# A change to a kernel

A Trainium2 kernel in Tile. Each change is traced through the code before it is run; then its result is given, and at the end why.

## The inputs

From the reference program:

~~~python
D_MODEL = 1024
BATCH = 1
SEQ = 1024
DEPTH = 2
N_MIXERS = 2
N_ATTN_LAYERS = (DEPTH + N_MIXERS - 1) // N_MIXERS
N_GMLP_LAYERS = DEPTH // N_MIXERS
HEAD_DIM = 64
N_HEADS = D_MODEL // HEAD_DIM
N_KV_HEADS = N_HEADS // 4
KV_GROUP = N_HEADS // N_KV_HEADS
Q_WIDTH = N_HEADS * HEAD_DIM
KV_WIDTH = N_KV_HEADS * HEAD_DIM
QKV_WIDTH = Q_WIDTH + 2 * KV_WIDTH
Q_BLOCK = 128
ROPE_THETA = 10000.0
ROPE_PAIRS_AXIS = HEAD_DIM // 4
GRID_W = 64
GMLP_FFN = 6 * D_MODEL
GMLP_HALF = GMLP_FFN // 2
GMLP_CHUNK = 128
GMLP_GROUPS = 16
GMLP_GROUP_WIDTH = GMLP_HALF // GMLP_GROUPS
MLP_HIDDEN = 4 * D_MODEL
N_MOD = 6
EPS = 1e-6
kernel_name = "hybrid_gqa_gmlp_adaln_encoder"
_drawn_inputs = setup_inputs
def setup_inputs(seed: int = 0) -> dict:
    key = jax.random.key(seed)
    ks = jax.random.split(key, 20)
    def nrm(k, shape, scale):
        return jax.random.normal(k, shape, jnp.float32) * scale
    return {
        "x": nrm(ks[0], (BATCH, SEQ, D_MODEL), 1.0),
        "c": nrm(ks[1], (BATCH, D_MODEL), 1.0),
        "ada_w": nrm(ks[2], (DEPTH, D_MODEL, N_MOD * D_MODEL), 0.5 * D_MODEL ** -0.5),
        "ada_b": nrm(ks[3], (DEPTH, N_MOD * D_MODEL), 0.01),
        "norm1_g": 1.0 + nrm(ks[4], (DEPTH, D_MODEL), 0.05),
        "norm2_g": 1.0 + nrm(ks[5], (DEPTH, D_MODEL), 0.05),
        "attn_w_qkv": nrm(ks[6], (N_ATTN_LAYERS, D_MODEL, QKV_WIDTH), D_MODEL ** -0.5),
        "attn_q_norm_g": 1.0 + nrm(ks[7], (N_ATTN_LAYERS, HEAD_DIM), 0.05),
        "attn_k_norm_g": 1.0 + nrm(ks[8], (N_ATTN_LAYERS, HEAD_DIM), 0.05),
        "attn_w_o": nrm(ks[9], (N_ATTN_LAYERS, Q_WIDTH, D_MODEL), Q_WIDTH ** -0.5),
        "gmlp_w_in": nrm(ks[10], (N_GMLP_LAYERS, D_MODEL, GMLP_FFN), D_MODEL ** -0.5),
        "gmlp_b_in": nrm(ks[11], (N_GMLP_LAYERS, GMLP_FFN), 0.01),
        "gmlp_ln_g": 1.0 + nrm(ks[12], (N_GMLP_LAYERS, GMLP_HALF), 0.05),
        "gmlp_ln_b": nrm(ks[13], (N_GMLP_LAYERS, GMLP_HALF), 0.01),
        "gmlp_w_s": nrm(ks[14], (N_GMLP_LAYERS, GMLP_GROUPS, GMLP_CHUNK, GMLP_CHUNK), GMLP_CHUNK ** -0.5),
        "gmlp_b_s": 1.0 + nrm(ks[15], (N_GMLP_LAYERS, GMLP_GROUPS, GMLP_CHUNK), 0.05),
        "gmlp_w_out": nrm(ks[16], (N_GMLP_LAYERS, GMLP_HALF, D_MODEL), GMLP_HALF ** -0.5),
        "mlp_w_in": nrm(ks[17], (DEPTH, D_MODEL, MLP_HIDDEN), D_MODEL ** -0.5),
        "mlp_w_out": nrm(ks[18], (DEPTH, MLP_HIDDEN, D_MODEL), MLP_HIDDEN ** -0.5),
    }
def setup_inputs(seed=0):
    import zlib
    import numpy as np
    out = dict(_drawn_inputs(seed))
    spreads = {}
    factors = {'norm1_g': 3.169,
     'attn_q_norm_g': 8.0,
     'attn_k_norm_g': 8.0,
     'gmlp_b_in': 8.0,
     'gmlp_ln_g': 5.684,
     'gmlp_ln_b': 48.039,
     'gmlp_b_s': 5.513}
    for name, (base, spread) in spreads.items():
        noise = np.random.default_rng([zlib.crc32(name.encode()), seed]).standard_normal(out[name].shape)
        drawn = base * np.exp(spread * noise) if base else spread * noise
        out[name] = __import__('jax').numpy.asarray(drawn.astype(out[name].dtype))
    for name, factor in factors.items():
        out[name] = (out[name] * factor).astype(out[name].dtype)
    return out
~~~

## The kernel

This version passes the check below.

~~~python
import math
from contextlib import ExitStack
import numpy as np
import concourse.bass as bass
import concourse.tile as tile
from concourse import mybir
from concourse._compat import with_exitstack
from concourse.masks import make_identity
F32 = mybir.dt.float32
F32R = mybir.dt.float32r
AF = mybir.ActivationFunctionType
ALU = mybir.AluOpType
AX = mybir.AxisListType
PSUM = bass.MemoryType.PSUM
P = 128
D = 1024
KT = 8
SEQ = 1024
HALF = 512
NH = 16
NKV = 4
HD = 64
EPS = 1e-6
CB = 512
INS = (
    "xT", "cond", "ada", "ada_b", "ng", "wqkv", "qkg", "wo", "wu", "wv", "bu", "bv",
    "lng", "lnb", "ws", "bs", "wgo", "wi", "wm", "rope", "sel",
)
@with_exitstack
def encoder_kernel(ctx: ExitStack, tc: tile.TileContext, t: dict, out: bass.AP):
    nc = tc.nc
    V, S, G, T = nc.vector, nc.scalar, nc.gpsimd, nc.tensor
    const = ctx.enter_context(tc.tile_pool(name="const", bufs=1))
    small = ctx.enter_context(tc.tile_pool(name="small", bufs=4))
    arena = ctx.enter_context(tc.tile_pool(name="arena", bufs=ARENA))
    uid = [0]
    def nm(s):
        uid[0] += 1
        return f"{s}_{uid[0]}"
    def pin(ins):
        tc.keep_in_program_order(ins)
    def slot(dt=F32, shape=(P, 512)):
        return arena.tile(list(shape), dt, tag="g", name=nm("g"))
    def f32(ap):
        return ap.bitcast(F32)
    ident = const.tile([P, P], F32, name="ident")
    make_identity(nc, ident)
    identr = const.tile([P, P], F32R, name="identr")
    V.tensor_copy(identr, ident)
    ones = const.tile([P, P], F32, name="ones")
    V.memset(ones, 1.0)
    epst = const.tile([P, 1], F32, name="epst")
    V.memset(epst, EPS)
    kv, kw = (2, CB), (KT, P)
    plan = [(("wo", m), kw) for _ in range(2) for m in range(KT)]
    def plan_mlp(l):
        p = [(("wi", l, m), kw) for _ in range(2) for m in range(4)]
        for b in range(1, 8):
            p += [(("wi", l, 4 * b), kw)]
            p += [(("wm", l, b - 1, mp), (2, 4, P)) for mp in range(4)]
            p += [(("wi", l, m), kw) for m in range(4 * b + 1, 4 * b + 4)]
        return p + [(("wm", l, 7, mp), (2, 4, P)) for _ in range(2) for mp in range(4)]
    plan += plan_mlp(0)
    for _ in range(2):
        plan += [(("wv", cb, kp), kv) for cb in range(6) for kp in range(4)]
        plan += [(("wu", ct), kw) for ct in range(4)]
        for b in range(6):
            if b < 5:
                plan += [(("wu", ct), kw) for ct in range(4 * b + 4, 4 * b + 8)]
            plan += [(("wgo", b, mp), (2, 4, P)) for mp in range(4)]
    plan += plan_mlp(1)
    issued = []
    def issue_w():
        key, shape = plan[len(issued)]
        raw = wpool.tile([P] + list(shape), F32, tag="wr", name=nm("wr"), bufs=RAW)
        src = t[key[0]]
        for i in key[1:]:
            src = src[i]
        nc.sync.dma_start(raw, src)
        hi = wpool.tile([P] + list(shape), F32R, tag="wh", name=nm("wh"))
        lo = wpool.tile([P] + list(shape), F32R, tag="wl", name=nm("wl"))
        S.copy(hi, raw)
        G.tensor_tensor(lo, raw, f32(hi), ALU.subtract)
        issued.append((key, hi, lo))
    used = [0]
    def load_w(*key):
        i = used[0]
        used[0] += 1
        while len(issued) < min(i + 1 + AHEAD, len(plan)):
            issue_w()
        k, hi, lo = issued[i]
        issued[i] = None
        assert k == key, (k, key)
        return hi, lo
    mod = const.tile([P, 2, 6, KT], F32, name="mod")
    adab = const.tile([P, 2, 6, KT], F32, name="adab")
    ng = const.tile([P, 2, 2, KT], F32, name="ng")
    amod = const.tile([P, 2, 2, KT], F32, name="amod")
    condb = const.tile([P, D], F32, name="condb")
    def mod_load(layer, j, k, rpool=None, pool_eng=False):
        raw = (rpool or wpool).tile([P, D], F32, tag="wr", name=nm("ada"), bufs=None if rpool else RAW)
        ld = nc.sync.dma_start(raw, t["ada"][layer, j * KT + k])
        if rpool is not qraw:
            pin(ld)
        acc = mod[:, layer, j, k : k + 1]
        if pool_eng:
            G.tensor_tensor(raw, raw, condb, ALU.mult)
            S.activation(raw, raw, AF.Identity, accum_out=acc)
            S.activation(acc, acc, AF.Identity, bias=adab[:, layer, j, k : k + 1])
        else:
            ins = V.scalar_tensor_tensor(raw, raw, 1.0, condb, ALU.mult, ALU.mult, accum_out=acc)
            if rpool is not qraw:
                pin(ins)
            V.tensor_tensor(acc, acc, adab[:, layer, j, k : k + 1], ALU.add)
    def mod_scale(layer, which, k):
        V.scalar_tensor_tensor(amod[:, layer, which, k : k + 1], mod[:, layer, 3 * which + 1, k : k + 1],
                               1.0, ng[:, layer, which, k : k + 1], ALU.add, ALU.mult)
    pending = [(0, j, k) for j in (2, 4, 3, 5) for k in range(KT)]
    pending += [(1, j, k) for j in (1, 0, 2, 4, 3, 5) for k in range(KT)]
    def mods(n, rpool=None, pool_eng=False):
        for _ in range(min(n, len(pending))):
            layer, j, k = pending.pop(0)
            mod_load(layer, j, k, rpool, pool_eng)
            if j in (1, 4):
                mod_scale(layer, j // 3, k)
    def rsqrt_small(ms, n):
        sd = small.tile([P, n], F32, tag="sd", name=nm("sd"))
        S.activation(sd, ms, AF.Sqrt)
        y = small.tile([P, n], F32, tag="y", name=nm("y"))
        V.reciprocal(y, sd)
        e = small.tile([P, n], F32, tag="e", name=nm("e"))
        V.tensor_tensor(e, y, y, ALU.mult)
        V.tensor_tensor(e, e, ms, ALU.mult)
        V.tensor_scalar(e, e, -0.5, 1.5, ALU.mult, ALU.add)
        r = small.tile([P, n], F32, tag="r", name=nm("r"))
        V.tensor_tensor(r, y, e, ALU.mult)
        return r
    class SquareSum:
        def __init__(self):
            self.acc = None
        def add(self, xk):
            sq = slot()
            S.activation(sq, xk, AF.Square)
            if self.acc is None:
                self.acc = sq
            else:
                V.tensor_tensor(self.acc, self.acc, sq, ALU.add)
    def norm_rstd(sqs, bank):
        acc = sqs.acc
        ps = bank("ss")[:, :4]
        for j in range(4):
            T.matmul(ps[:, j : j + 1], acc[:, j * P : (j + 1) * P], ones[:, 0:1], start=True, stop=True)
        ms = small.tile([P, 4], F32, tag="ms", name=nm("ms"))
        V.tensor_scalar(ms, ps, 1.0 / D, EPS, ALU.mult, ALU.add)
        r = rsqrt_small(ms, 4)
        dg = slot()
        for j in range(4):
            V.tensor_scalar_mul(dg[:, j * P : (j + 1) * P], ident, r[:, j : j + 1])
        ps = bank("rb")
        T.matmul(ps, ones, dg, start=True, stop=True)
        rb = slot()
        S.copy(rb, ps)
        return rb
    def norm_u(xk, layer, which, k, rb):
        u = slot()
        V.scalar_tensor_tensor(u, xk, amod[:, layer, which, k : k + 1], rb, ALU.mult, ALU.mult)
        return u
    def norm_hl(u, layer, which, k):
        sh = mod[:, layer, 3 * which, k : k + 1]
        hi = slot(F32R)
        S.activation(hi, u, AF.Identity, bias=sh)
        lo = slot(F32R)
        V.scalar_tensor_tensor(lo, u, sh, f32(hi), ALU.add, ALU.subtract)
        return hi, lo
    def norm_apply(xt, layer, which, rb):
        us, hs = [], []
        for k in range(KT + 1):
            if k < KT:
                us.append(norm_u(xt[k], layer, which, k, rb))
            if k:
                hs.append(norm_hl(us[k - 1], layer, which, k - 1))
        return hs
    def load_x(hf, k):
        x_ = slot()
        nc.sync.dma_start(x_, t["xT"][k * P : (k + 1) * P, hf * HALF : (hf + 1) * HALF])
        return x_
    p_x = ctx.enter_context(tc.tile_pool(name="p_x", bufs=4, space=PSUM))
    def bank_x(s, shape=(P, 512), dt=F32):
        return p_x.tile(list(shape), dt, tag="mm", name=nm(s))
    def bank_y(s, shape=(P, 512), dt=F32):
        return p_y.tile(list(shape), dt, tag="mm", name=nm(s))
    rowsum = const.tile([P, 8, NH], F32, name="rowsum")
    es_a = ctx.enter_context(ExitStack())
    ps_s = es_a.enter_context(tc.tile_pool(name="ps_s", bufs=2, space=PSUM))
    def bank_s(s, shape=(P, 512), dt=F32):
        return ps_s.tile([P, SEQ], dt, tag="s", name=nm(s))[: shape[0], : shape[1]]
    qn = {}
    kst = {}
    vt = {}
    deferred = []
    with ExitStack() as es:
        qraw = es.enter_context(tc.tile_pool(name="qraw", bufs=RAWQ))
        wqp = es.enter_context(tc.tile_pool(name="wqp", bufs=16))
        wq = {}
        def qkv_w(cb, kp, eng, keep=False):
            raw = qraw.tile([P, 2, CB], F32, tag="wr", name=nm("wr"), bufs=RAWQ)
            nc.sync.dma_start(raw, t["wqkv"][cb, kp])
            for i in range(2):
                if not keep:
                    hi, lo = slot(F32R), slot(F32R)
                else:
                    hi = wqp.tile([P, CB], F32R, tag="w", name=nm("wq"))
                    lo = wqp.tile([P, CB], F32R, tag="w", name=nm("wq"))
                S.copy(hi, raw[:, i])
                eng.tensor_tensor(lo, raw[:, i], f32(hi), ALU.subtract)
                wq[(cb, 2 * kp + i)] = (hi, lo)
        def qkv_mm(cb, kp, ps, hp):
            for i in range(2):
                k = 2 * kp + i
                wh, wl = wq[(cb, k)]
                for j in range(4):
                    hh = hp[k][0][:, j * P : (j + 1) * P]
                    hl = hp[k][1][:, j * P : (j + 1) * P]
                    T.matmul(ps[j], hh, wh, start=k == 0, stop=False)
                    T.matmul(ps[j], hh, wl, start=False, stop=False)
                    T.matmul(ps[j], hl, wh, start=False, stop=k == KT - 1)
        def banks(y):
            if not y:
                return [bank_x("qkv") for _ in range(4)]
            r = []
            for _ in range(2):
                b = ps_s.tile([P, SEQ], F32, tag="s", name=nm("qkv"))
                r += [b[:, :512], b[:, 512:]]
            return r
        def k_copies(ps):
            raws = []
            for jj in range(2):
                raw = slot()
                for i in range(2):
                    S.copy(raw[:, i * 256 : (i + 1) * 256], ps[2 * jj + i][:, :256])
                raws.append(raw)
            return raws
        def q_copies(ps):
            raws = []
            for j in range(4):
                raw = slot()
                S.copy(raw, ps[j])
                raws.append(raw)
            return raws
        def values(hf, ps):
            for j in range(4):
                v_ = slot(F32R)
                vv = v_.rearrange("p (g s d) -> p g s d", g=NKV, s=2)
                pv = ps[j][:, 256:].rearrange("p (g d) -> p g d", g=NKV)
                S.copy(vv[:, :, 0], pv)
                V.tensor_tensor(vv[:, :, 1], pv, f32(vv[:, :, 0]), ALU.subtract)
                vt[hf * 4 + j] = v_
        def heads(ap, nt=1):
            return ap.rearrange("p (t h d) -> p t h d", t=nt, d=HD)
        def qk_sums(src):
            ss = small.tile([P, len(src), 8], F32, tag="qss", name=nm("qss"))
            for j in range(len(src)):
                sq = slot()
                S.activation(sq, src[j], AF.Square)
                V.tensor_reduce(ss[:, j], sq.rearrange("p (h d) -> p h d", d=HD), AX.X, ALU.add)
            return ss
        def qk_rope(src, i, tt, nt=1):
            def tab(s, a, n):
                c = rt[i][s][:, tt * HD : (tt + nt) * HD].rearrange("p (t d) -> p t d", t=nt)[:, :, a : a + n]
                return c.unsqueeze(2).broadcast_to([P, nt, 8 // nt, n])
            dst, t2 = slot(), slot()
            xv, tv = heads(src, nt), heads(t2, nt)
            V.tensor_tensor(heads(dst, nt), xv, tab(0, 0, HD), ALU.mult)
            for a, b in ((0, 32), (32, 0)):
                V.tensor_tensor(tv[:, :, :, a : a + 32], xv[:, :, :, b : b + 32], tab(1, a, 32), ALU.mult)
            G.tensor_tensor(dst, dst, t2, ALU.add)
            return dst
        def qk_rstd(ss):
            ms = ss.rearrange("p a b -> p (a b)")
            V.tensor_scalar(ms, ms, 1.0 / HD, EPS, ALU.mult, ALU.add)
            return rsqrt_small(ms, ms.shape[1])
        def q_sums(src):
            return qk_rstd(qk_sums(src))
        def qk_scale(dst, r, j):
            h8 = dst.rearrange("p (h d) -> p h d", d=HD)
            G.tensor_tensor(h8, h8, r[:, j * 8 : (j + 1) * 8].unsqueeze(2).broadcast_to([P, 8, HD]), ALU.mult)
        def q_rope(hf, cb, src, r, js):
            for j in js:
                d = qk_rope(src[j], 0, hf * 4 + j)
                qk_scale(d, r, j)
                qn[(hf * 4 + j, cb - 1)] = d
        def k_rows(hf, src):
            kd = [qk_rope(src[j], 1, hf * 4 + 2 * j, 2) for j in range(2)]
            r = qk_rstd(qk_sums(src))
            for j in range(2):
                qk_scale(kd[j], r, j)
            return kd
        def k_split(kd):
            kk = []
            for j in range(4):
                kh, kl = slot(F32R), slot(F32R)
                src = heads(kd[j // 2], 2)[:, j % 2].unsqueeze(2).broadcast_to([P, NKV, 2, HD])
                hv = kh.rearrange("p (g s d) -> p g s d", g=NKV, s=2)
                S.copy(hv, src)
                V.tensor_tensor(kl.rearrange("p (g s d) -> p g s d", g=NKV, s=2), src, f32(hv), ALU.subtract)
                kk.append((kh, kl))
            return kk
        def kstacks(hf, kk, bank):
            for g in range(NKV):
                for s in range(2):
                    pt = bank("kt", dt=F32R)
                    for j in range(4):
                        T.transpose(pt[:, j * P : (j + 1) * P], kk[j][s][:, g * P : (g + 1) * P], identr)
                    d_ = slot(F32R)
                    S.copy(d_, f32(pt))
                    kst[(g, hf, s)] = d_
        xs = [load_x(0, k) for k in range(KT)]
        nc.sync.dma_start(condb, t["cond"].broadcast_to([P, D]))
        sq0, sq1 = SquareSum(), SquareSum()
        for k in range(KT):
            sq0.add(xs[k])
        S.activation(condb, condb, AF.Silu)
        for l in range(2):
            nc.sync.dma_start(adab[:, l], t["ada_b"][l])
            nc.sync.dma_start(ng[:, l], t["ng"][l])
        rb = norm_rstd(sq0, bank_x)
        hs = []
        def first_h(kp):
            us = []
            for k in (2 * kp, 2 * kp + 1):
                mod_load(0, 1, k, qraw)
                mod_scale(0, 0, k)
                mod_load(0, 0, k, qraw, True)
            for k in (2 * kp, 2 * kp + 1):
                us.append(norm_u(xs[k], 0, 0, k, rb))
            for i in range(2):
                hs.append(norm_hl(us[i], 0, 0, 2 * kp + i))
        rt = []
        def tables():
            cs = [slot(), slot()]
            nc.sync.dma_start(cs[0], t["rope"][0])
            nc.sync.dma_start(cs[1], t["rope"][1])
            gb = small.tile([P, 4 * HD], F32, tag="gb", name="gb", bufs=1)
            for i in range(2):
                for s in range(2):
                    nc.sync.dma_start(gb[:, (2 * i + s) * HD : (2 * i + s + 1) * HD],
                                      t["qkg"][i, s : s + 1].broadcast_to([P, HD]))
            for i in range(2):
                row = []
                for s in range(2):
                    r_ = slot()
                    g_ = gb[:, (2 * i + s) * HD : (2 * i + s + 1) * HD]
                    V.scalar_tensor_tensor(
                        r_.rearrange("p (a d) -> p a d", d=HD),
                        cs[s].rearrange("p (a d) -> p a d", d=HD),
                        0.125 if i == 0 else 1.0,
                        g_.unsqueeze(1).broadcast_to([P, 8, HD]), ALU.mult, ALU.mult)
                    row.append(r_)
                rt.append(row)
        pk, pq = banks(True), banks(False)
        for cb, kp in ((0, 0), (0, 1), (1, 0), (0, 2), (1, 1), (0, 3), (1, 2), (1, 3)):
            if cb == 0:
                first_h(kp)
            qkv_w(cb, kp, V if cb else G, cb == 0)
            if (cb, kp) == (1, 2):
                rk = k_copies(pk)
                values(0, pk)
                tables()
                qkv_w(2, 0, G)
            if (cb, kp) == (1, 3):
                kd = k_rows(0, rk)
            qkv_mm(cb, kp, pq if cb else pk, hs)
        xs1 = [load_x(1, k) for k in range(KT)]
        ps = banks(True)
        kk = k_split(kd)
        qkv_w(2, 1, G)
        qkv_mm(2, 0, ps, hs)
        r1 = q_copies(pq)
        rr = q_sums(r1)
        qkv_w(2, 2, G)
        qkv_mm(2, 1, ps, hs)
        q_rope(0, 1, r1, rr, (0, 1))
        for k in range(KT):
            sq1.add(xs1[k])
        qkv_w(2, 3, G)
        qkv_mm(2, 2, ps, hs)
        rb1 = norm_rstd(sq1, bank_x)
        q_rope(0, 1, r1, rr, (2, 3))
        hs1 = norm_apply(xs1, 0, 0, rb1)
        qkv_mm(2, 3, ps, hs)
        pk = banks(False)
        qkv_mm(0, 0, pk, hs1)
        qkv_mm(0, 1, pk, hs1)
        rr = q_sums(ps)
        qkv_mm(0, 2, pk, hs1)
        q_rope(0, 2, ps, rr, (0, 1, 2, 3))
        qkv_mm(0, 3, pk, hs1)
        rk = k_copies(pk)
        values(1, pk)
        pq = banks(True)
        qkv_w(2, 0, V, True)
        qkv_mm(1, 0, pq, hs1)
        kd = k_rows(1, rk)
        kstacks(0, kk, bank_x)
        qkv_w(2, 1, V, True)
        qkv_mm(1, 1, pq, hs1)
        kk = k_split(kd)
        qkv_mm(1, 2, pq, hs1)
        qkv_w(2, 2, V, True)
        kstacks(1, kk, bank_x)
        qkv_mm(1, 3, pq, hs1)
        qkv_w(2, 3, V, True)
        r1 = q_copies(pq)
        ps = banks(False)
        qkv_mm(2, 0, ps, hs1)
        rr = q_sums(r1)
        qkv_mm(2, 1, ps, hs1)
        q_rope(1, 1, r1, rr, (0, 1))
        qkv_mm(2, 2, ps, hs1)
        q_rope(1, 1, r1, rr, (2, 3))
        qkv_mm(2, 3, ps, hs1)
        r2 = q_copies(ps)
        rr2 = []
        deferred.append(lambda: rr2.append(q_sums(r2)))
        for j in range(4):
            deferred.append(lambda j=j: q_rope(1, 2, r2, rr2[0], (j,)))
        del hs, hs1, xs, xs1, rb, rb1, ps, pk, pq, rk, kk, kd, sq0, sq1, wq, r1
    wpool = ctx.enter_context(tc.tile_pool(name="wpool", bufs=3))
    x = [[None] * KT, [None] * KT]
    on = {}
    sel = []
    ot = {}
    rT = {}
    def load_sel():
        for i in range(2):
            raw, s_ = slot(F32, (32, 512)), slot(F32R, (32, 512))
            nc.sync.dma_start(raw, t["sel"][:, i * 512 : (i + 1) * 512])
            V.tensor_copy(s_, raw)
            sel.append(s_)
    def wo_sums(hf):
        ri = small.tile([P, 4, NH], F32, tag="ri", name=nm("ri"), bufs=1)
        V.reciprocal(ri, rowsum[:, 4 * hf : 4 * hf + 4])
        rs = small.tile([P, 4, 2, NH], F32R, tag="rs", name=nm("rs"), bufs=1)
        V.tensor_copy(rs[:, :, 0], ri)
        V.tensor_tensor(rs[:, :, 1], ri, f32(rs[:, :, 0]), ALU.subtract)
        pt = bank_x("rt", (32, 512), F32R)
        for j in range(4):
            T.transpose(pt[:, j * P : (j + 1) * P], rs[:, j].rearrange("p s h -> p (s h)"), identr)
        rT[hf] = slot(F32R, (32, 512))
        S.copy(rT[hf], f32(pt))
    def wo_prep(hf, dt):
        pb = bank_x("bc")
        T.matmul(pb, sel[dt // 4][:, (dt % 4) * P : (dt % 4 + 1) * P], rT[hf], start=True, stop=True)
        o_ = ot.pop((dt, hf))
        V.tensor_tensor(o_, o_, pb, ALU.mult)
        hi, lo = slot(F32R), slot(F32R)
        S.copy(hi, o_)
        V.tensor_tensor(lo, o_, f32(hi), ALU.subtract)
        on[(dt, hf)] = (hi, lo)
    def wo_mm(hf, m, bank, sq):
        wh, wl = load_w("wo", m)
        ps = bank("wo")
        for k in range(KT):
            hi, lo = on[(k, hf)]
            T.matmul(ps, wh[:, k], hi, start=k == 0, stop=False)
            T.matmul(ps, wh[:, k], lo, start=False, stop=False)
            T.matmul(ps, wl[:, k], hi, start=False, stop=k == KT - 1)
        V.scalar_tensor_tensor(x[hf][m], ps, mod[:, 0, 2, m : m + 1], x[hf][m], ALU.mult, ALU.add)
        sq.add(x[hf][m])
    sqA, sqB = SquareSum(), SquareSum()
    with ExitStack() as es:
        ppool = es.enter_context(tc.tile_pool(name="ppool", bufs=PBUFS))
        QE = [G.tensor_copy if QPOOL else S.copy]
        def q_stage(qq, g):
            qh = []
            for j in range(2):
                q_ = qn[(2 * qq + j, g // 2)]
                src = q_[:, (g % 2) * 256 : (g % 2) * 256 + 256].rearrange("p (h d) -> p h d", h=4)
                d_ = slot(F32R)
                dv = d_.rearrange("p (h s d) -> p h s d", h=4, s=2)
                QE[0](dv[:, :, 0], src)
                G.tensor_tensor(dv[:, :, 1], src, f32(dv[:, :, 0]), ALU.subtract)
                qh.append(d_)
            return qh
        def q_trans(qh, hp, qst):
            pt = bank_x("qt", dt=F32R)
            for h in range(2):
                for j in range(2):
                    pin(T.transpose(pt[:, (2 * h + j) * P : (2 * h + j + 1) * P],
                                    qh[j][:, (2 * hp + h) * P : (2 * hp + h + 1) * P], identr))
            d_ = slot(F32R)
            pin(S.copy(d_, f32(pt)))
            qst.append(d_)
        class Unit:
            pass
        def s_stage(u, j):
            ps = ps_s.tile([P, SEQ], F32, tag="s", name=nm("s"))
            lhs = u.qst[u.h4 // 2][:, ((u.h4 % 2) * 2 + j) * P : ((u.h4 % 2) * 2 + j + 1) * P]
            for sh in range(2):
                for s in range(2):
                    pin(T.matmul(ps[:, sh * 512 : (sh + 1) * 512], lhs, kst[(u.g, sh, s)],
                                 start=s == 0, stop=s == 1))
            mx = small.tile([P, 1], F32, tag="mx", name=nm("mx"))
            pin(V.tensor_reduce(mx, ps, AX.X, ALU.max, negate=True))
            u.s.append((ps, mx))
        def e_stage(u, j):
            ps, mx = u.s[j]
            p_ = ppool.tile([P, SEQ], F32, tag="p", name=nm("p"))
            pin(S.activation(p_, ps, AF.Exp, bias=mx,
                             accum_out=rowsum[:, 2 * u.qq + j, u.head : u.head + 1]))
            u.p.append(p_)
        def t_stage(u, sp):
            pt = bank_x("t")
            for s in range(2):
                for j in range(2):
                    pin(T.transpose(pt[:, (2 * s + j) * P : (2 * s + j + 1) * P],
                                    u.p[j][:, (2 * sp + s) * P : (2 * sp + s + 1) * P], ident))
            hi = slot(F32R)
            pin(S.copy(hi, pt))
            u.t.append((pt, hi))
        def h_stage(u, sp):
            pt, hi = u.t[sp]
            lo = slot(F32R)
            pin(V.tensor_tensor(lo, pt, f32(hi), ALU.subtract))
            u.pt.append((hi, lo))
        def v_stage(u, sp):
            if sp == 0:
                u.po = bank_x("o", (P, 256))
            hi, lo = u.pt[sp]
            for s in range(2):
                st = 2 * sp + s
                for part, src in ((0, hi), (1, lo)):
                    pin(T.matmul(u.po, vt[st][:, u.g * P : (u.g + 1) * P], src[:, s * 256 : (s + 1) * 256],
                                 start=st == 0 and part == 0, stop=st == 7 and part == 1))
            if sp < 3:
                return
            dt, hf = u.head // 2, u.qq // 2
            if (dt, hf) not in ot:
                ot[(dt, hf)] = slot()
            a = (u.head % 2) * 64
            b = 64 - a
            dst = ot[(dt, hf)][a : a + 64, (u.qq % 2) * 256 : (u.qq % 2) * 256 + 256]
            pin(S.copy(dst, u.po[b : b + 64]))
            u.fin = (dst, u.po[a : a + 64])
        def f_stage(u, _):
            dst, src = u.fin
            pin(V.tensor_tensor(dst, src, dst, ALU.add))
        stages = dict(s=s_stage, e=e_stage, t=t_stage, h=h_stage, v=v_stage, f=f_stage)
        units = []
        for qq in range(4):
            for g in range(NKV):
                for h4 in range(4):
                    u = Unit()
                    u.qq, u.g, u.h4, u.head = qq, g, h4, 4 * g + h4
                    u.s, u.p, u.t, u.pt = [], [], [], []
                    units.append(u)
        nu = len(units)
        qh = q_stage(0, 0)
        nxt = []
        q_trans(qh, 0, nxt)
        q_trans(qh, 1, nxt)
        for i in range(nu + 2):
            u0 = units[i] if i < nu else None
            u1 = units[i - 1] if 0 < i <= nu else None
            u2 = units[i - 2] if i > 1 else None
            if u0:
                if i % 4 == 0:
                    qst, nxt = nxt, []
                u0.qst = qst
            for op in ORDER.split():
                f, w, j = op[0], int(op[1]), int(op[2])
                if f == "m":
                    if deferred:
                        deferred.pop(0)()
                    elif WO_AT <= i < WO_AT + 10:
                        if i == WO_AT:
                            load_sel()
                        elif i == WO_AT + 1:
                            wo_sums(0)
                        else:
                            wo_prep(0, i - WO_AT - 2)
                    elif MODS and (i % MODS == 1 or i >= nu):
                        mods(1, None, MODP)
                elif f == "q":
                    if i % 4 == 1 and w == 0 and i + 3 < nu:
                        qh = q_stage(units[i + 3].qq, units[i + 3].g)
                    if i % 4 > 1 and w == 1 and i + 2 < nu:
                        q_trans(qh, i % 4 - 2, nxt)
                else:
                    u = (u0, u1, u2)[w]
                    if u:
                        stages[f](u, j)
            if i == nu - 1:
                x[0] = [load_x(0, k) for k in range(KT)]
            if i == nu:
                wo_mm(0, 0, bank_x, sqA)
        del qn, kst, vt
    es_a.close()
    p_y = ctx.enter_context(tc.tile_pool(name="p_y", bufs=4, space=PSUM))
    adar = ctx.enter_context(tc.tile_pool(name="adar", bufs=2))
    def mlp_evac(ps):
        r = slot()
        S.activation(r, ps, AF.Relu)
        hi, lo = slot(F32R), slot(F32R)
        S.activation(hi, r, AF.Square)
        V.tensor_tensor(r, r, r, ALU.mult)
        V.tensor_tensor(lo, r, f32(hi), ALU.subtract)
        return hi, lo
    def mlp_in(layer, m, hs, hid, halves):
        mods(2, adar)
        wh, wl = load_w("wi", layer, m)
        ps = {hf: bank_x("in") for hf in halves}
        for k in range(KT):
            for hf in halves:
                T.matmul(ps[hf], wh[:, k], hs[hf][k][0], start=k == 0, stop=False)
                T.matmul(ps[hf], wh[:, k], hs[hf][k][1], start=False, stop=False)
            for hf in halves:
                T.matmul(ps[hf], wl[:, k], hs[hf][k][0], start=False, stop=k == KT - 1)
        for hf in halves:
            hid[(m, hf)] = mlp_evac(ps[hf])
    def out_block(wsrc, g, hid, b, halves, done=None, hook=None):
        for mp in range(4):
            if hook and mp == 1:
                hook()
            wh, wl = load_w(*wsrc, b, mp)
            for i in range(2):
                m = 2 * mp + i
                ps = {hf: bank_y("out") for hf in halves}
                for kt in range(4):
                    for hf in halves:
                        hi, lo = hid[(4 * b + kt, hf)]
                        T.matmul(ps[hf], wh[:, i, kt], hi, start=kt == 0, stop=False)
                        T.matmul(ps[hf], wh[:, i, kt], lo, start=False, stop=False)
                    for hf in halves:
                        hi, lo = hid[(4 * b + kt, hf)]
                        T.matmul(ps[hf], wl[:, i, kt], hi, start=False, stop=kt == 3)
                for hf in halves:
                    V.scalar_tensor_tensor(x[hf][m], ps[hf], g[:, m : m + 1], x[hf][m], ALU.mult, ALU.add)
                    if done:
                        done(hf, m)
    def mlp(layer, hA, sqB, done, hook):
        hs = {0: hA}
        hid = {}
        for m in range(4):
            mlp_in(layer, m, hs, hid, (0,))
            if m == 0:
                hs[1] = norm_apply(x[1], layer, 1, norm_rstd(sqB, bank_y))
        for m in range(4):
            mlp_in(layer, m, hs, hid, (1,))
        for b in range(1, 8):
            mlp_in(layer, 4 * b, hs, hid, (0, 1))
            out_block(("wm", layer), mod[:, layer, 5], hid, b - 1, (0, 1))
            for m in range(4 * b + 1, 4 * b + 4):
                mlp_in(layer, m, hs, hid, (0, 1))
        out_block(("wm", layer), mod[:, layer, 5], hid, 7, (0,), done)
        out_block(("wm", layer), mod[:, layer, 5], hid, 7, (1,), done, hook)
    wo_sums(1)
    for m in range(1, KT):
        wo_prep(1, m - 1)
        if m == KT - 1:
            wo_prep(1, m)
        if m == 3:
            x[1] = [load_x(1, k) for k in range(KT)]
        wo_mm(0, m, bank_y, sqA)
        mods(WOM, adar)
    for m in range(KT):
        wo_mm(1, m, bank_y, sqB)
        if m == 1:
            hA = norm_apply(x[0], 0, 1, norm_rstd(sqA, bank_x))
    bu = const.tile([P, 24], F32, name="bu")
    lng = const.tile([P, 24], F32, name="lng")
    lnb = const.tile([P, 24], F32, name="lnb")
    nc.sync.dma_start(bu, t["bu"])
    nc.sync.dma_start(lng, t["lng"])
    nc.sync.dma_start(lnb, t["lnb"])
    sq = {0: SquareSum(), 1: SquareSum()}
    h1 = {}
    def add_sq(hf, m):
        sq[hf].add(x[hf][m])
    def norm_hook(hf, which, bank):
        def hook():
            h1[hf] = norm_apply(x[hf], 1, which, norm_rstd(sq[hf], bank))
            sq[hf] = SquareSum()
        return hook
    mlp(0, hA, sqB, add_sq, norm_hook(0, 0, bank_x))
    pieces = {}
    for ct in range(24):
        i, r = divmod(ct, 3)
        if r == 0:
            pieces[ct] = ((2 * i, 0, P),)
        elif r == 1:
            pieces[ct] = ((2 * i, 0, 64), (2 * i + 1, 64, 64))
        else:
            pieces[ct] = ((2 * i + 1, 0, P),)
    ws = []
    bt = [slot() for _ in range(6)]
    def gmlp_consts():
        for i in range(4):
            w_ = slot()
            nc.sync.dma_start(w_, t["ws"][:, i * 512 : (i + 1) * 512])
            ws.append(w_)
        for i in range(4):
            ps = bank_y("rs")
            T.matmul(ps, ones, ws[i], start=True, stop=True)
            bb = slot()
            nc.sync.dma_start(bb, t["bs"][:, i * 512 : (i + 1) * 512].broadcast_to([P, 512]))
            for ct in range(24):
                for g, a, n in pieces[ct]:
                    if g // 4 == i:
                        V.scalar_tensor_tensor(
                            bt[ct // 4][a : a + n, (ct % 4) * P : (ct % 4 + 1) * P],
                            ps[a : a + n, (g % 4) * P : (g % 4 + 1) * P], lnb[a : a + n, ct : ct + 1],
                            bb[a : a + n, (g % 4) * P : (g % 4 + 1) * P], ALU.mult, ALU.add)
    def gmlp_half(hf, hs, hook, early=None):
        st = small.tile([P, 4, 6, 6], F32, tag="st", name=nm("st"), bufs=2)
        vs = []
        for cb in range(6):
            ps = [(bank_x, bank_y)[cb % 2]("v") for _ in range(4)]
            if early and cb == 1:
                early()
            bvt = slot()
            nc.sync.dma_start(bvt, t["bv"][:, cb * CB : (cb + 1) * CB].broadcast_to([P, CB]))
            for kp in range(4):
                wh, wl = load_w("wv", cb, kp)
                for i in range(2):
                    k = 2 * kp + i
                    for j in range(4):
                        hh = hs[k][0][:, j * P : (j + 1) * P]
                        hl = hs[k][1][:, j * P : (j + 1) * P]
                        T.matmul(ps[j], hh, wh[:, i], start=k == 0, stop=False)
                        T.matmul(ps[j], hh, wl[:, i], start=False, stop=False)
                        T.matmul(ps[j], hl, wh[:, i], start=False, stop=k == KT - 1)
            row = []
            for j in range(4):
                v_ = slot()
                V.tensor_tensor(v_, ps[j], bvt, ALU.add)
                S.activation(v_, v_, AF.Gelu)
                V.bn_stats(st[:, j, cb], v_)
                row.append(v_)
            vs.append(row)
        mv = small.tile([P, 4, 2], F32, tag="mv", name=nm("mv"), bufs=2)
        for j in range(4):
            V.bn_aggr(mv[:, j], st[:, j].rearrange("p a b -> p (a b)"))
        ms = small.tile([P, 4], F32, tag="ms", name=nm("ms"))
        V.tensor_scalar(ms, mv[:, :, 1], EPS, None, ALU.add)
        r = rsqrt_small(ms, 4)
        nmr = small.tile([P, 4], F32, tag="nmr", name=nm("nmr"))
        V.scalar_tensor_tensor(nmr, mv[:, :, 0], -1.0, r, ALU.mult, ALU.mult)
        for cb in range(6):
            for j in range(4):
                V.tensor_scalar(vs[cb][j], vs[cb][j], r[:, j : j + 1], nmr[:, j : j + 1], ALU.mult, ALU.add)
        us = {}
        uv = {}
        def u_block(b):
            for ct in range(4 * b, 4 * b + 4):
                wh, wl = load_w("wu", ct)
                ps = bank_x("u")
                for k in range(KT):
                    T.matmul(ps, wh[:, k], hs[k][0], start=k == 0, stop=False)
                    T.matmul(ps, wh[:, k], hs[k][1], start=False, stop=False)
                    T.matmul(ps, wl[:, k], hs[k][0], start=False, stop=k == KT - 1)
                u_ = slot()
                S.activation(u_, ps, AF.Gelu, bias=bu[:, ct : ct + 1])
                us[ct] = u_
        def mix_block(b):
            for ct in range(4 * b, 4 * b + 4):
                ps = bank_x("mix")
                c0 = (ct % 4) * P
                for j in range(4):
                    for g, a, n in pieces[ct]:
                        T.matmul(ps[a : a + n, j * P : (j + 1) * P], vs[b][j][:, c0 + a : c0 + a + n],
                                 ws[g // 4][:, (g % 4) * P : (g % 4 + 1) * P], start=True, stop=True)
                w_ = slot()
                V.scalar_tensor_tensor(
                    w_.rearrange("p (n q) -> p n q", n=4), ps.rearrange("p (n q) -> p n q", n=4),
                    lng[:, ct : ct + 1],
                    bt[ct // 4][:, c0 : c0 + P].unsqueeze(1).broadcast_to([P, 4, P]), ALU.mult, ALU.add)
                V.tensor_tensor(w_, w_, us.pop(ct), ALU.mult)
                hi, lo = slot(F32R), slot(F32R)
                S.copy(hi, w_)
                V.tensor_tensor(lo, w_, f32(hi), ALU.subtract)
                uv[(ct, hf)] = (hi, lo)
        u_block(0)
        for b in range(6):
            mix_block(b)
            if b < 5:
                u_block(b + 1)
            if b == 4:
                hook()
            out_block(("wgo",), mod[:, 1, 2], uv, b, (hf,), add_sq if b == 5 else None)
    gmlp_half(0, h1[0], norm_hook(1, 0, bank_y), gmlp_consts)
    gmlp_half(1, h1[1], norm_hook(0, 1, bank_y))
    def store(hf, m):
        nc.sync.dma_start(out[m * P : (m + 1) * P, hf * HALF : (hf + 1) * HALF], x[hf][m])
    mlp(1, h1[0], sq[1], store, None)
ARENA = 73
PBUFS = 4
RAW = 2
RAWQ = 4
AHEAD = 1
DVE_LO = ()
WO_AT = 50
MODS = 6
WOM = 2
MODP = False
QPOOL = True
ORDER = "s00 t10 t11 h10 e00 s01 h11 m00 v20 v21 t12 e01 v22 v23 h12 t13 f20 q10 h13 q00"
def _pack(inp):
    a = {k: np.ascontiguousarray(v) for k, v in inp.items()}
    t = {}
    t["xT"] = a["x"][0].T
    t["cond"] = a["c"]
    t["ada"] = a["ada_w"].transpose(0, 2, 1).reshape(2, 48, P, D)
    t["ada_b"] = a["ada_b"].reshape(2, 6, KT, P).transpose(0, 3, 1, 2)
    t["ng"] = np.stack([a["norm1_g"], a["norm2_g"]], 1).reshape(2, 2, KT, P).transpose(0, 3, 1, 2)
    perm = np.concatenate([np.arange(0, HD, 2), np.arange(1, HD, 2)])
    hp = (np.arange(20)[:, None] * HD + perm[None]).reshape(-1)
    w = a["attn_w_qkv"][0]
    wq, wk, wv = w[:, hp[:1024]], w[:, hp[1024:1280]], w[:, 1280:]
    w = np.concatenate([wk, wv, wq], 1)
    t["wqkv"] = w.reshape(4, 2, P, 3, CB).transpose(3, 0, 2, 1, 4)
    sw = np.concatenate([perm[32:], perm[:32]])
    gq, gk = a["attn_q_norm_g"][0], a["attn_k_norm_g"][0]
    t["qkg"] = np.stack([np.stack([gq[perm], gq[sw]]), np.stack([gk[perm], gk[sw]])])
    t["wo"] = a["attn_w_o"][0].reshape(KT, P, KT, P).transpose(2, 1, 0, 3)
    gw = a["gmlp_w_in"][0]
    t["wu"] = gw[:, :3072].reshape(KT, P, 24, P).transpose(2, 1, 0, 3)
    t["wv"] = gw[:, 3072:].reshape(4, 2, P, 6, CB).transpose(3, 0, 2, 1, 4)
    t["bu"] = a["gmlp_b_in"][0, :3072].reshape(24, P).T
    t["bv"] = a["gmlp_b_in"][:, 3072:]
    t["lng"] = a["gmlp_ln_g"][0].reshape(24, P).T
    t["lnb"] = a["gmlp_ln_b"][0].reshape(24, P).T
    t["ws"] = a["gmlp_w_s"][0].transpose(2, 0, 1).reshape(P, 2048)
    t["bs"] = a["gmlp_b_s"].reshape(1, 2048)
    t["wgo"] = a["gmlp_w_out"][0].reshape(6, 4, P, 4, 2, P).transpose(0, 3, 2, 4, 1, 5)
    t["wi"] = a["mlp_w_in"].reshape(2, KT, P, 32, P).transpose(0, 3, 2, 1, 4)
    t["wm"] = a["mlp_w_out"].reshape(2, 8, 4, P, 4, 2, P).transpose(0, 1, 4, 3, 5, 2, 6)
    pos = np.arange(SEQ)
    row = (pos // 64 - 8).astype(np.float32)
    col = (pos % 64 - 32).astype(np.float32)
    inv = (10000.0 ** (-np.arange(16, dtype=np.float32) / np.float32(16))).astype(np.float32)
    ang = np.concatenate([row[:, None] * inv, col[:, None] * inv], -1).astype(np.float64)
    cos, sin = np.cos(ang), np.sin(ang)
    rope = np.stack([np.concatenate([cos, cos], -1), np.concatenate([-sin, sin], -1)]).astype(np.float32)
    t["rope"] = rope.reshape(2, 8, P, HD).transpose(0, 2, 1, 3).reshape(2, P, 512)
    sel = np.zeros((32, KT, P), np.float32)
    for dt in range(KT):
        for m in range(P):
            sel[2 * dt + m // 64, dt, m] = 1.0
            sel[16 + 2 * dt + m // 64, dt, m] = 1.0
    t["sel"] = sel.reshape(32, KT * P)
    return {k: np.ascontiguousarray(t[k]) for k in INS}
def kernel(**inputs):
    import concourse.bacc as _bacc
    from concourse.bass_utils import run_bass_kernel_spmd as _run
    t = _pack({k: np.asarray(v) for k, v in inputs.items()})
    nc = _bacc.Bacc("TRN2", target_bir_lowering=False, num_devices=1)
    arrays, aps = {}, {}
    for k, v in t.items():
        arrays[f"in_{k}_dram"] = v
        aps[k] = nc.dram_tensor(f"in_{k}_dram", v.shape, mybir.dt.from_np(v.dtype), kind="ExternalInput").ap()
    out = nc.dram_tensor("out_0_dram", (D, SEQ), F32, kind="ExternalOutput").ap()
    with tile.TileContext(nc) as tc:
        encoder_kernel(tc, aps, out)
    r = _run(nc, [arrays], core_ids=[0])
    got = r.results[0]["out_0_dram"]
    return np.ascontiguousarray(np.asarray(got).T)[None]
~~~

## The check

Each version is built for the chip and then run in the instruction-level simulator with its race detector on. The run must end, and the outputs must be finite and agree with the reference within bounds. A version can fail by a data race, a semaphore race, a deadlock, NaN or inf, wrong values, a read of memory that it has not written, or a refusal by the build. The simulator fills memory that was never written with NaN and refuses most reads of bytes that still belong to an earlier tile. Tile gives a tile its slot at its first write; tiles of one tag take their slots in the order in which the code first writes them, while other ready work may be reordered; a deadlock over slots is found when the kernel is built. The race detector takes semaphore waits and drains, with what follows from them, as order. Queue order serves between TensorE's matmuls and transposes, except in the row-tile case below; on another engine it does not order a compute instruction's write after an earlier compute instruction's read, whatever the distance. It also counts as data races, when nothing orders them, two engines on one PSUM bank and 32-partition quadrant, reads included; two matmuls from different row tiles of one tiling mode into one bank and quadrant; and two Pool instructions in which different Q7 cores both read or both write the same 16 partitions, the cores being counted from each operand's start partition. A wait on an engine's compute instruction covers its earlier compute instructions. Most reads of SBUF or PSUM bytes last written under another tensor's name are refused, padding included.

## Change 1, to the kernel above

~~~diff
--- before.py
+++ after.py
@@ -31,8 +31,8 @@
     nc = tc.nc
     V, S, G, T = nc.vector, nc.scalar, nc.gpsimd, nc.tensor
     const = ctx.enter_context(tc.tile_pool(name="const", bufs=1))
-    small = ctx.enter_context(tc.tile_pool(name="small", bufs=4))
-    arena = ctx.enter_context(tc.tile_pool(name="arena", bufs=ARENA))
+    small = ctx.enter_context(tc.tile_pool(name="small", bufs=3))
+    mem = ctx.enter_context(tc.tile_pool(name="mem", bufs=1))
     uid = [0]
     def nm(s):
         uid[0] += 1
@@ -40,7 +40,11 @@
     def pin(ins):
         tc.keep_in_program_order(ins)
     def slot(dt=F32, shape=(P, 512)):
-        return arena.tile(list(shape), dt, tag="g", name=nm("g"))
+        return mem.tile(list(shape), dt, tag="t", name=nm("t"), bufs=SLOTS["t"])
+    def xslot(dt=F32):
+        return mem.tile([P, 512], dt, tag="x", name=nm("x"), bufs=SLOTS["x"])
+    def wide(tag, dt=F32, shape=(1024,)):
+        return mem.tile([P] + list(shape), dt, tag=tag, name=nm(tag), bufs=SLOTS[tag])
     def f32(ap):
         return ap.bitcast(F32)
     ident = const.tile([P, P], F32, name="ident")
@@ -72,13 +76,13 @@
     issued = []
     def issue_w():
         key, shape = plan[len(issued)]
-        raw = wpool.tile([P] + list(shape), F32, tag="wr", name=nm("wr"), bufs=RAW)
+        raw = wide("w", F32, shape)
         src = t[key[0]]
         for i in key[1:]:
             src = src[i]
         nc.sync.dma_start(raw, src)
-        hi = wpool.tile([P] + list(shape), F32R, tag="wh", name=nm("wh"))
-        lo = wpool.tile([P] + list(shape), F32R, tag="wl", name=nm("wl"))
+        hi = wide("s", F32R, shape)
+        lo = wide("s", F32R, shape)
         S.copy(hi, raw)
         G.tensor_tensor(lo, raw, f32(hi), ALU.subtract)
         issued.append((key, hi, lo))
@@ -97,10 +101,10 @@
     ng = const.tile([P, 2, 2, KT], F32, name="ng")
     amod = const.tile([P, 2, 2, KT], F32, name="amod")
     condb = const.tile([P, D], F32, name="condb")
-    def mod_load(layer, j, k, rpool=None, pool_eng=False):
-        raw = (rpool or wpool).tile([P, D], F32, tag="wr", name=nm("ada"), bufs=None if rpool else RAW)
+    def mod_load(layer, j, k, tag="w", pool_eng=False):
+        raw = wide(tag)
         ld = nc.sync.dma_start(raw, t["ada"][layer, j * KT + k])
-        if rpool is not qraw:
+        if tag == "w":
             pin(ld)
         acc = mod[:, layer, j, k : k + 1]
         if pool_eng:
@@ -109,7 +113,7 @@
             S.activation(acc, acc, AF.Identity, bias=adab[:, layer, j, k : k + 1])
         else:
             ins = V.scalar_tensor_tensor(raw, raw, 1.0, condb, ALU.mult, ALU.mult, accum_out=acc)
-            if rpool is not qraw:
+            if tag == "w":
                 pin(ins)
             V.tensor_tensor(acc, acc, adab[:, layer, j, k : k + 1], ALU.add)
     def mod_scale(layer, which, k):
@@ -117,10 +121,10 @@
                                1.0, ng[:, layer, which, k : k + 1], ALU.add, ALU.mult)
     pending = [(0, j, k) for j in (2, 4, 3, 5) for k in range(KT)]
     pending += [(1, j, k) for j in (1, 0, 2, 4, 3, 5) for k in range(KT)]
-    def mods(n, rpool=None, pool_eng=False):
+    def mods(n, pool_eng=False):
         for _ in range(min(n, len(pending))):
             layer, j, k = pending.pop(0)
-            mod_load(layer, j, k, rpool, pool_eng)
+            mod_load(layer, j, k, "w", pool_eng)
             if j in (1, 4):
                 mod_scale(layer, j // 3, k)
     def rsqrt_small(ms, n):
@@ -181,7 +185,7 @@
                 hs.append(norm_hl(us[k - 1], layer, which, k - 1))
         return hs
     def load_x(hf, k):
-        x_ = slot()
+        x_ = xslot()
         nc.sync.dma_start(x_, t["xT"][k * P : (k + 1) * P, hf * HALF : (hf + 1) * HALF])
         return x_
     p_x = ctx.enter_context(tc.tile_pool(name="p_x", bufs=4, space=PSUM))
@@ -198,19 +202,17 @@
     kst = {}
     vt = {}
     deferred = []
-    with ExitStack() as es:
-        qraw = es.enter_context(tc.tile_pool(name="qraw", bufs=RAWQ))
-        wqp = es.enter_context(tc.tile_pool(name="wqp", bufs=16))
+    if True:
         wq = {}
         def qkv_w(cb, kp, eng, keep=False):
-            raw = qraw.tile([P, 2, CB], F32, tag="wr", name=nm("wr"), bufs=RAWQ)
+            raw = wide("c", F32, (2, CB))
             nc.sync.dma_start(raw, t["wqkv"][cb, kp])
             for i in range(2):
                 if not keep:
                     hi, lo = slot(F32R), slot(F32R)
                 else:
-                    hi = wqp.tile([P, CB], F32R, tag="w", name=nm("wq"))
-                    lo = wqp.tile([P, CB], F32R, tag="w", name=nm("wq"))
+                    hl = wide("s" if kp < 2 else "w", F32R)
+                    hi, lo = hl[:, :CB], hl[:, CB:]
                 S.copy(hi, raw[:, i])
                 eng.tensor_tensor(lo, raw[:, i], f32(hi), ALU.subtract)
                 wq[(cb, 2 * kp + i)] = (hi, lo)
@@ -311,7 +313,7 @@
                     pt = bank("kt", dt=F32R)
                     for j in range(4):
                         T.transpose(pt[:, j * P : (j + 1) * P], kk[j][s][:, g * P : (g + 1) * P], identr)
-                    d_ = slot(F32R)
+                    d_ = xslot(F32R)
                     S.copy(d_, f32(pt))
                     kst[(g, hf, s)] = d_
         xs = [load_x(0, k) for k in range(KT)]
@@ -328,9 +330,9 @@
         def first_h(kp):
             us = []
             for k in (2 * kp, 2 * kp + 1):
-                mod_load(0, 1, k, qraw)
+                mod_load(0, 1, k, "c")
                 mod_scale(0, 0, k)
-                mod_load(0, 0, k, qraw, True)
+                mod_load(0, 0, k, "c", True)
             for k in (2 * kp, 2 * kp + 1):
                 us.append(norm_u(xs[k], 0, 0, k, rb))
             for i in range(2):
@@ -340,7 +342,7 @@
             cs = [slot(), slot()]
             nc.sync.dma_start(cs[0], t["rope"][0])
             nc.sync.dma_start(cs[1], t["rope"][1])
-            gb = small.tile([P, 4 * HD], F32, tag="gb", name="gb", bufs=1)
+            gb = wide("c")
             for i in range(2):
                 for s in range(2):
                     nc.sync.dma_start(gb[:, (2 * i + s) * HD : (2 * i + s + 1) * HD],
@@ -425,7 +427,6 @@
         for j in range(4):
             deferred.append(lambda j=j: q_rope(1, 2, r2, rr2[0], (j,)))
         del hs, hs1, xs, xs1, rb, rb1, ps, pk, pq, rk, kk, kd, sq0, sq1, wq, r1
-    wpool = ctx.enter_context(tc.tile_pool(name="wpool", bufs=3))
     x = [[None] * KT, [None] * KT]
     on = {}
     sel = []
@@ -469,7 +470,6 @@
         sq.add(x[hf][m])
     sqA, sqB = SquareSum(), SquareSum()
     with ExitStack() as es:
-        ppool = es.enter_context(tc.tile_pool(name="ppool", bufs=PBUFS))
         QE = [G.tensor_copy if QPOOL else S.copy]
         def q_stage(qq, g):
             qh = []
@@ -505,7 +505,7 @@
             u.s.append((ps, mx))
         def e_stage(u, j):
             ps, mx = u.s[j]
-            p_ = ppool.tile([P, SEQ], F32, tag="p", name=nm("p"))
+            p_ = wide("c")
             pin(S.activation(p_, ps, AF.Exp, bias=mx,
                              accum_out=rowsum[:, 2 * u.qq + j, u.head : u.head + 1]))
             u.p.append(p_)
@@ -580,7 +580,7 @@
                         else:
                             wo_prep(0, i - WO_AT - 2)
                     elif MODS and (i % MODS == 1 or i >= nu):
-                        mods(1, None, MODP)
+                        mods(1, MODP)
                 elif f == "q":
                     if i % 4 == 1 and w == 0 and i + 3 < nu:
                         qh = q_stage(units[i + 3].qq, units[i + 3].g)
@@ -597,7 +597,6 @@
         del qn, kst, vt
     es_a.close()
     p_y = ctx.enter_context(tc.tile_pool(name="p_y", bufs=4, space=PSUM))
-    adar = ctx.enter_context(tc.tile_pool(name="adar", bufs=2))
     def mlp_evac(ps):
         r = slot()
         S.activation(r, ps, AF.Relu)
@@ -607,7 +606,7 @@
         V.tensor_tensor(lo, r, f32(hi), ALU.subtract)
         return hi, lo
     def mlp_in(layer, m, hs, hid, halves):
-        mods(2, adar)
+        mods(2)
         wh, wl = load_w("wi", layer, m)
         ps = {hf: bank_x("in") for hf in halves}
         for k in range(KT):
@@ -662,7 +661,7 @@
         if m == 3:
             x[1] = [load_x(1, k) for k in range(KT)]
         wo_mm(0, m, bank_y, sqA)
-        mods(WOM, adar)
+        mods(WOM)
     for m in range(KT):
         wo_mm(1, m, bank_y, sqB)
         if m == 1:
@@ -793,12 +792,8 @@
     def store(hf, m):
         nc.sync.dma_start(out[m * P : (m + 1) * P, hf * HALF : (hf + 1) * HALF], x[hf][m])
     mlp(1, h1[0], sq[1], store, None)
-ARENA = 73
-PBUFS = 4
-RAW = 2
-RAWQ = 4
+SLOTS = {"t": 56, "x": 16, "w": 4, "s": 5, "c": 4}
 AHEAD = 1
-DVE_LO = ()
 WO_AT = 50
 MODS = 6
 WOM = 2
~~~

### Trace

1. Hunks in order.
 - `small` goes from 4 to 3 buffers. Pool `arena` (73 slots) becomes pool `mem`.
 - `slot()` takes tag "t" (56 × 2 KiB), `xslot()` tag "x" (16 × 2 KiB), `wide()` tags "w" 4, "s" 5 and "c" 4 (4 KiB each).
 - `issue_w`: raw in "w", hi and lo in "s".
 - `mod_load` and `mods`: a tag replaces the pool; pins go by `tag == "w"`.
 - `load_x` and the `kst` tiles use `xslot`.
 - `qkv_w`: raw in "c"; kept weights are two halves of one wide tile, "s" for kp < 2, else "w".
 - `gb` and the softmax tile `p_` go to "c".
 - Pools `qraw`, `wqp`, `wpool`, `ppool` and `adar` go, and `SLOTS` replaces the constants.

2. Space, in bytes per partition, with tiles padded to 32.
 - mem: 56·2048 + 16·2048 + 13·4096 = 200704.
 - const: ident, identr and ones 1536, epst 32, mod and adab 768, ng and amod 256, condb 4096, rowsum 512, bu, lng and lnb 288; sum 7488.
 - small: sd, y, e, r at 128·3 each = 1536; ms 96; qss 384; mx 96; nmr 96; ri 256; rs 512; st 1152; mv 64; sum 4192.
 - Total 212384, against about 212,800 usable (the Trainium skill's SBUF page gives about 208 KiB). It fits with about 400 to spare.

3. Tag "x". `xs` takes 8 and `xs1` 8. `kstacks(0)` and `kstacks(1)` write 8 each, after the last reads of `xs` (in `first_h`) and `xs1` (in `norm_apply`). `x[0]` is loaded at `i == nu - 1`, after unit 63's `s_stage`, the last reader of `kst`; `x[1]` comes later. At most 16 are live in code order, so this tag closes.

4. Tags "s" and "w" in the projection. `qkv_w(0, kp, ..., True)` takes 4 "s" and 4 "w". The second kept set, `qkv_w(2, 0, V, True)` on, is written after `qkv_mm(0, 3, pk, hs1)`, the last read of the first set. In the MLP, `AHEAD = 1` holds two pairs, 4 of 5 "s". Both halves of each kept tile are written, by `S.copy` and by `eng.tensor_tensor`, before the matmuls. `gb` is read only in its first 256 columns, which four DMAs fill. Closed.

5. Tag "t" in the first half. Question: do 56 slots hold the live tiles?
 - After (0,3): `hs` 16 and weights (1,0),(1,1) 8, giving 24 once `rb` is dead.
 - At (1,2): weights +4, `rk` 2, `vt` 4, `rt` 4 (with `cs` 2 briefly), weights (2,0) 4, giving 42.
 - At (1,3): weights +4 = 46; `kd` replaces `rk`, still 46.
 - `k_split(kd)`: +8 for `kk`, −2 for `kd`, giving 52. `qkv_w(2, 1, G)` gives 56, exactly full.
 - `qkv_mm(2, 0, ps, hs)` is the last reader of weights (2,0) and also of `hs[0]` and `hs[1]`, since each k is read only at its own kp. 8 slots return: 48.

6. Onward to the second half.
 - `r1` +4 = 52, with a square temporary 53. `qkv_w(2, 2, G)` reaches 56 and `qkv_mm(2, 1)` returns 8: 48.
 - `q_rope(0, 1, r1, rr, (0, 1))` exchanges two `r1` for two `qn`: 48. The `sq1` accumulator gives 49, `qkv_w(2, 3, G)` 53, and `qkv_mm(2, 2)` returns 8: 45.
 - `norm_rstd` swaps the accumulator for `rb1`, and the other two rows are again an exchange: 45.
 - `norm_apply(xs1, 0, 0, rb1)` adds 16, which would be 61. However `qkv_mm(2, 3, ps, hs)` does not depend on it; as ready work it can go first and return 8. So this place does not lock.
 - Afterwards: `hs1` 16, weights (1,·) 16, `vt` 4, `rt` 4, `kk` 8, `qn` 4. Sum 52.

7. Are all 52 really alive? `hs1` is read later by `qkv_mm(1, ...)` and `qkv_mm(2, ..., hs1)`. Weights (1,·) are not kept, so they lie in "t", and are read by `qkv_mm(1, kp, pq, hs1)`. `vt` and `qn` serve attention. `rt[1]` is read by `k_rows(1, rk)` and `rt[0]` by the deferred `q_rope`. `kk` is read by `kstacks(0, kk, bank_x)`. Every one of those readers stands below the next step's code.

8. Next allocations in code order: `rr = q_sums(ps)` uses passing temporaries, 53 or 54. Then `q_rope(0, 2, ps, rr, (0, 1, 2, 3))`, whose `qk_rope` writes `dst` first, then `t2`. Here the source is `ps` in PSUM, so no `r1` slots return as the rows finish.
 - j=0: 53, 54, back to 53 after the G add.
 - j=1: 54, 55, back to 54.
 - j=2: 55, 56, back to 55.
 - j=3: `dst` is the 56th; `t2` needs a 57th.

9. Can other ready work free one slot, as in step 6? The candidates are taken in turn.
 - `kk` through `kstacks(0)`: its `bank_x` tiles follow `pk = banks(False)` in the same PSUM tag, which has 4 buffers, all four held by `pk`. `pk` is released only by `k_copies(pk)` and `values(1, pk)`. Their outputs `raw` and `v_` are "t" tiles first written after `t2`, so they wait behind it.
 - Weights (1,·) through `qkv_mm(1, 0, pq, hs1)`: `pq = banks(True)` needs both `ps_s` tiles (bufs=2). The second is held by `ps` for rows 2 and 3 until row 3's `V.tensor_tensor(tv[...], xv[...], ...)` reads it, and that instruction writes `t2`. Matmuls for j=0 and j=1 alone release no weight, since j=2 and j=3 read the same tile.
 - `hs1`: needs column block 2 in the second half, on `banks(False)` after `pk`. Blocked likewise.
 - `rt[1]`: `k_rows(1, rk)` needs `rk`, a later "t" tile.
 - - `vt`, `qn` and `rt[0]`: their last readers are in attention, beyond all of this.
 The cycle is complete: `t2` waits for a slot, and every release waits for `t2` or a tile behind it.

10. Could a different order avoid it? First writes within "t" keep code order, so neither `raw` nor any later tile may overtake `t2`, and the 52 earlier tiles must all have their slots by then. All passing temporaries are already counted as freed. The count is therefore a lower bound on any schedule. The earlier version had 73 slots with `xs` and `xs1` dead here, so 57 fitted.

11. Remaining places, briefly. `mx` has at most two live, so 3 buffers suffice; tag "r" holds `rr` across one norm, so two. The pins on "w" loads follow code order. No new operand breaks an engine rule: G still reads only SBUF, and the split kept tiles are used as unit-step halves.

12. Ranking: the "t" shortage at row 3 of `q_rope(0, 2, ps, ...)` is certain on every schedule and is met while the kernel is built. The space sum is tight but fits. The forecast is a slot deadlock found by the build.

Verdict before the run: it deadlocks (chance of passing: 7 in 100).

### Result

The version deadlocked.

~~~text
DeadlockException: Deadlock detected!
Tile t_248_1072 (needed by I-1074, InstTensorTensor from kernel.py::277) is waiting for a slot of tag 't' of pool 'mem' (bufs=56); all of that tag's slots are held by t_101_504, t_102_507, t_103_510, t_104_513, t_108_525, t_109_527, t_110_529, t_111_531, t_118_569, t_119_570, t_120_573, t_121_574, t_143_651, t_144_652, t_145_655, t_146_656, t_147_659, t_148_660, t_149_663, t_150_664, t_174_767, t_176_774, t_200_864, t_202_871, t_206_882, t_207_884, t_209_888, t_210_890, t_212_894, t_213_896, t_215_900, t_216_902, t_218_906, t_219_908, t_221_912, t_222_914, t_224_918, t_225_920, t_226_922, t_22 [cut]
Tile w_515_2157 (needed by I-2158, InstDMACopy from kernel.py::106) is waiting for a slot of tag 'w' of pool 'mem' (bufs=4); all of that tag's slots are held by w_299_1316, w_300_1319, w_318_1404, w_319_1407.
Tile qkv_256_1121 (needed by I-1136, InstMatmult from kernel.py::226) is waiting for a slot of tag 's' of pool 'ps_s' (bufs=2); all of that tag's slots are held by qkv_142_650, qkv_255_1120.
Tile kt_271_1186 (needed by I-1187, InstMatmult from kernel.py::315) is waiting for a slot of tag 'mm' of pool 'p_x' (bufs=4); all of that tag's slots are held by qkv_228_950, qkv_229_951, qkv_230_952, qkv_231_953.
If the tiles on a line above must be live at the same time, raise bufs= for their tag or give some of them another tag.
  line 858, in kernel: with tile.TileContext(nc) as tc:
~~~

## Trying a fix

Steps 8 and 9 found it: t_248_1072 is row 3's `t2`, the 57th tile for bufs=56; qkv_256_1121 and kt_271_1186 are step 9's blocked releases. The cut "t" list shows t_143 to t_150, likely `kk`, which fits in "x" beside `xs1`.

~~~diff
--- before.py
+++ after.py
@@ -298,8 +298,8 @@
                 qk_scale(kd[j], r, j)
             return kd
-        def k_split(kd):
+        def k_split(kd, new=slot):
             kk = []
             for j in range(4):
-                kh, kl = slot(F32R), slot(F32R)
+                kh, kl = new(F32R), new(F32R)
                 src = heads(kd[j // 2], 2)[:, j % 2].unsqueeze(2).broadcast_to([P, NKV, 2, HD])
                 hv = kh.rearrange("p (g s d) -> p g s d", g=NKV, s=2)
@@ -375,5 +375,5 @@
         xs1 = [load_x(1, k) for k in range(KT)]
         ps = banks(True)
-        kk = k_split(kd)
+        kk = k_split(kd, xslot)
         qkv_w(2, 1, G)
         qkv_mm(2, 0, ps, hs)
~~~

Row 3 now peaks at 49 in "t", and `rk` with `vt` reach 54. "x" holds 8 `xs1` plus 8 `kk`, then 8 `kk` plus 8 `kst`: 16. The second `kk` stays in "t". Space is unchanged. The main risk is hidden: `mix_block(0)` reaches 56 only if its matmuls run ahead and free `vs[0]`, and `u_block(1)` needs `out_block` for b = 0 to run ahead. Both look possible, so a pass is likely. Chance of passing: 82 in 100.

The patched version passed the check.

The pass confirms that eight slots taken off "t" end the deadlock and that "x" can carry the first `kk`; the patched version was not run on a chip. It cures the fault and keeps the change. It gives up some freedom in "x": the `kk` writes wait for readers of `xs`. The code-order excess that remains, 59 in `u_block(1)` against 56, passed but still relies on reordering.

## Why change 1 failed

The rule is that tiles of one tag are first written in code order and a slot returns only after its tile's last use, read or write. The first half comes from the check's statement; the message lists the tiles that still hold their slots. Before the change the arena had 73 slots, and with `xs` and `xs1` dead at this place the 57 tiles fitted.

On a chip. The build stops while the instructions are being ordered, so no program exists and nothing reaches a chip.

The trace in hindsight. Steps 7 to 9 decided it and hold: the 52 live tiles, the 57th slot at row 3, and the blocked releases. Recounts of steps 2, 5 and 6 give the same 212384 bytes, 56 and 61. The result bears step 6 out, since `hs1` tiles appear among the holders, so `norm_apply` did not lock. The patched version adds no tile slot, so its pass shows that the margin of step 2, about 400 bytes, was enough, and that the places step 11 passed over briefly do not lock.

To carry over. When a shared tag is shrunk, count its live tiles at each allocation in code order, and where the count exceeds `bufs`, check whether enough of the tiles' last readers can run first, following every slot those readers wait for, in SBUF tags and PSUM tags alike.
